# A change to a kernel

A Trainium2 kernel in Tile. Each change is traced through the code before it is run; then its result is given, and at the end why.

## The inputs

From the reference program:

~~~python
D_MODEL = 2048
BATCH = 1
SEQ = 256
DEPTH = 2
NORM_EPS = 1e-6
BLOCK = 128
LRU_WIDTH = 1024
LRU_BLOCKS = 8
LRU_BLOCK_DIM = LRU_WIDTH // LRU_BLOCKS
CONV_WIDTH = 4
LRU_C = 8.0
SWA_Q_HEADS = 16
SWA_KV_HEADS = 2
SWA_HEAD_DIM = 64
SWA_GROUP = SWA_Q_HEADS // SWA_KV_HEADS
SWA_WIDTH = SWA_Q_HEADS * SWA_HEAD_DIM
SWA_KV_WIDTH = SWA_KV_HEADS * SWA_HEAD_DIM
WINDOW = 128
EVEN_SPLITS = [LRU_WIDTH, LRU_WIDTH, SWA_WIDTH, SWA_KV_WIDTH, SWA_KV_WIDTH, SWA_WIDTH]
EVEN_IN = sum(EVEN_SPLITS)
EVEN_MIX = LRU_WIDTH + SWA_WIDTH
MLA_HEADS = 8
MLA_Q_RANK = 768
MLA_KV_RANK = 512
MLA_NOPE = 128
MLA_ROPE = 64
MLA_V = 128
MLA_WIDTH = MLA_HEADS * MLA_V
ROPE_THETA = 10000.0
DIFF_HEADS = 8
DIFF_QK = 64
DIFF_V = 2 * DIFF_QK
DIFF_QK_WIDTH = DIFF_HEADS * 2 * DIFF_QK
DIFF_WIDTH = DIFF_HEADS * DIFF_V
DIFF_LAYER_IDX = 1
DIFF_LAMBDA_INIT = 0.8 - 0.6 * math.exp(-0.3 * DIFF_LAYER_IDX)
ODD_IN = sum(ODD_SPLITS)
ODD_MIX = MLA_WIDTH + DIFF_WIDTH
GRID_W = 64
CTX_LEN = 256
def setup_inputs(seed=0):
    out = dict(first_inputs(seed))
    for name, value in second_inputs(seed + 1).items():
        if name != "x":
            out[name + "_2"] = value
    return out
def setup_inputs(seed=0):
    import zlib
    import numpy as np
    out = dict(_drawn_inputs(seed))
    spreads = {}
    factors = {'l0_gate_x_b': 8.0,
     'l0_gate_a_b': 8.0,
     'l0_sinks': 6.919,
     'l1_q_norm': 8.0,
     'l1_kv_norm': 8.0,
     'l1_lambda_q2': 4.414,
     'l1_lambda_k2': 3.03,
     'l1_subln': 4.736,
     'norm_w_2': 4.799,
     'final_norm_w_2': 2.816}
    for name, (base, spread) in spreads.items():
        noise = np.random.default_rng([zlib.crc32(name.encode()), seed]).standard_normal(out[name].shape)
        drawn = base * np.exp(spread * noise) if base else spread * noise
        out[name] = __import__('jax').numpy.asarray(drawn.astype(out[name].dtype))
    for name, factor in factors.items():
        out[name] = (out[name] * factor).astype(out[name].dtype)
    return out
~~~

## The kernel

This version passes the check below. Parts that the changes do not touch are left out, as marked.

~~~python
import math
import numpy as np
import concourse.bass as bass
import concourse.tile as tile
from concourse import mybir
F32 = mybir.dt.float32
F32R = mybir.dt.float32r
AF = mybir.ActivationFunctionType
ALU = mybir.AluOpType
AX = mybir.AxisListType
T = 256
EPS = 1e-6
NEG = -1.0e30
LAMBDA_INIT = 0.8 - 0.6 * math.exp(-0.3)
PAR = [
    ("g", 32), ("fg", 16), ("cw", 32), ("cb", 8), ("gxb", 8), ("gab", 8), ("lam", 8),
    ("qn", 6), ("kvn", 4), ("subln", 1), ("adab", 96), ("nw", 32), ("odw", 96),
    ("c", 16), ("cc", 16), ("sinks", 16), ("decay", 16),
]
PAR_OFF = {}
_o = 0
for _n, _w in PAR:
    PAR_OFF[_n] = _o
    _o += _w
PAR_W = _o
class Slots:
    def __init__(self, pool, tag, n):
        self.pool, self.tag = pool, tag
        self.free = [f"{tag}{i}" for i in range(n)]
        self.held = {}
        self.count = 0
    def take(self, shape, dt=F32):
        tag = self.free.pop(0)
        self.count += 1
        t = self.pool.tile(shape, dt, tag=tag, name=f"{tag}_{self.count}")
        self.held[id(t)] = (tag, t)
        return t
    def give(self, *tiles):
        for t in tiles:
            self.free.append(self.held.pop(id(t))[0])
class Task:
    def __init__(self, gen, prio):
        self.gen, self.prio, self.done, self.ready = gen, prio, False, 0.0
        self.link = None, 0.0
class Load:
    def __init__(self, k, eng, cost):
        self.k, self.eng, self.cost, self.at = k, eng, cost, 0.0
    def __getattr__(self, name):
        f = getattr(self.eng, name)
        def call(*a, **kw):
            o = kw["out"] if "out" in kw else a[0]
            n = 1
            for d in o.shape[1:]:
                n *= d
            k = self.k
            if k.last is not self:
                if k.last is not None:
                    self.at = max(self.at, k.chain + k.HOP)
                k.last = self
            self.at += self.cost(name, n, kw)
            k.chain = self.at
            return f(*a, **kw)
        return call
def dve_cost(name, n, kw):
    if name in ("tensor_copy", "tensor_scalar", "memset"):
        return 0.08 + n * 0.55e-3
    if name == "reciprocal":
        return 0.08 + n * 6.3e-3
    if name == "tensor_tensor_scan":
        return 0.08 + n * 2.1e-3
    if name in ("reduce_max", "reduce_sum"):
        return 0.08 + 1.05e-3 * (768 if name == "reduce_max" else 512)
    return 0.08 + n * 1.05e-3
def act_cost(name, n, kw):
    return 0.13 + n * 0.8e-3 + (1.3 if kw.get("func") in (AF.Sqrt, AF.Sigmoid) else 0.0)
def pe_cost(name, n, kw):
    if name == "transpose":
        return 0.11
    return max(n, 128) * (0.42e-3 if kw["lhsT"].dtype == F32R else 1.69e-3)
class Op:
    def __init__(self, k, nkt):
        self.k, self.nkt = k, nkt
        self.tiles = {}
    def need(self, kt):
        g = kt // 4
        if g not in self.tiles:
            self.tiles[g] = self.k.get(self.k.S8, [128, 2, 4, T], F32R)
        return self.tiles[g]
    def hi(self, kt):
        return self.tiles[kt // 4][:, 0, kt % 4, :]
    def lo(self, kt):
        return self.tiles[kt // 4][:, 1, kt % 4, :]
    def put(self, kt, z, n=2):
        t = self.need(kt)
        hi = t[:, 0, kt % 4:kt % 4 + n, :]
        self.k.A.copy(hi, z)
        self.k.V.tensor_sub(t[:, 1, kt % 4:kt % 4 + n, :], z, hi.bitcast(F32))
    def free(self):
        self.k.S8.give(*self.tiles.values())
        self.tiles = {}
class Chunk:
    def __init__(self, src, C, KT, banks, pre=None, sub_pre=None, post=None, tail=0):
        self.src, self.C, self.KT, self.banks = src, C, KT, banks
        self.pre, self.sub_pre, self.post, self.tail = pre, sub_pre, post, tail
class Rms:
    def __init__(self, k, acc):
        self.k, self.acc = k, acc
        self.n = 0
        self.ps = None
    def square(self, out, x, cols=None):
        if cols is None:
            self.k.A.activation(out=out, in_=x, func=AF.Square)
        else:
            for i, c in enumerate(cols):
                self.k.A.activation(out=out[:, i, :], in_=x[:, i, :], func=AF.Square, scale=c)
    def add(self, x, cols=None):
        first = self.n == 0
        self.n += 1
        sq = self.acc if first else self.k.ev()
        self.square(sq, x, cols)
        if not first:
            self.k.V.tensor_add(self.acc, self.acc, sq)
    def matmul(self, o, start, stop, n=2):
        for i in range(n):
            self.k.P.matmul(self.ps[:, 0:T], lhsT=self.k.ones, rhs=o[:, i, :], start=start and i == 0, stop=stop and i == n - 1)
    def fold(self):
        self.k.V.tensor_add(self.acc[:, 0, :], self.acc[:, 0, :], self.acc[:, 1, :])
    def sum_acc(self):
        self.ps = self.k.get(self.k.PB, [128, 512])
        self.matmul(self.acc, True, False, 1)
    def last(self, x, cols=None):
        self.lastsq = self.k.ev()
        for i in range(2):
            self.square(self.lastsq[:, i:i + 1, :], x[:, i:i + 1, :], None if cols is None else cols[i:i + 1])
    def sums(self):
        self.matmul(self.lastsq, False, True)
        return self.ps[:, 0:T]
    def rstd(self, out, n):
        self.k.rstd(out, self.sums(), n)
        self.k.PB.give(self.ps)
class Kern:
    LA = 3
    LAH = 4
    SQ = (8, 10, 14, 16)
    L0AH = 4
    TAIL = (1, 2, 1, 2, 3)
    RB = 4
    AHEAD = (3.0, 2.0)
    MARGIN = 0.3
    HOP = 0.0
    def __init__(self, tc, a, out, stop=None):
        self.tc, self.a, self.out, self.stop = tc, a, out, stop
        self.nc = tc.nc
        self.V, self.A, self.P = (
            Load(self, e, c) for e, c in ((tc.nc.vector, dve_cost), (tc.nc.scalar, act_cost), (tc.nc.tensor, pe_cost)))
        self.last, self.chain = None, 0.0
        self.pend = [], []
        self.tasks = []
        self.chunks = []
        self.dq = 0.0
        self.quiet = False
    def spawn(self, gen, prio=0):
        t = Task(gen, prio)
        self.tasks.append(t)
        self.tasks.sort(key=lambda x: x.prio)
        return t
    def ahead(self, prio):
        if self.quiet:
            return -1e9
        return self.AHEAD[0] if prio <= 0 else self.AHEAD[1]
    def round(self, forced=False, upto=99):
        moved = False
        for t in list(self.tasks):
            if t.prio > upto:
                break
            while True:
                if not forced:
                    late = max(self.V.at, self.A.at) - self.P.at
                    if late > self.ahead(t.prio) or t.ready > self.P.at - self.MARGIN:
                        break
                self.last, self.chain = t.link
                try:
                    c = next(t.gen)
                    t.link = self.last, self.chain
                except StopIteration:
                    t.done = True
                    self.tasks.remove(t)
                    moved = True
                    break
                if c is None:
                    break
                moved = True
                if forced or c != "go":
                    t.ready = max(self.chain, c) if c != "go" else 0.0
                    break
        return moved
    def force(self, cond, upto=99):
        while not cond():
            if not self.round(True, upto) and not self.round(True):
                raise RuntimeError("background work is stuck")
    def finish(self, *tasks):
        self.force(lambda: all(t.done for t in tasks), max(t.prio for t in tasks) if tasks else 0)
    def get(self, slots, shape, dt=F32):
        self.force(lambda: slots.free)
        return slots.take(shape, dt)
    def bget(self, slots, n, shape, dt=F32):
        while len(slots.free) < n:
            yield None
        return [slots.take(shape, dt) for _ in range(n)]
    def dma(self, out, in_):
        n = 4
        for d in out.shape:
            n *= d
        self.dq = max(self.dq, self.P.at) + n / 360e3
        self.nc.sync.dma_start(out=out, in_=in_)
        return self.dq + 3.0
    def ev(self):
        return self.evp.tile([128, 2, T], F32, tag="ev", name="ev")
    def add(self, *a, **kw):
        c = Chunk(*a, **kw)
        self.chunks.append(c)
        return c
    def run(self):
        subs, raws, off = [], [], 0
        for c in self.chunks:
            nr = ns = max(1, 1024 // c.C)
            for r0 in range(0, c.KT, nr):
                n = min(nr, c.KT - r0)
                raws.append([c, r0, n, None, off])
                off += 128 * n * c.C
                for s0 in range(r0, r0 + n, ns):
                    m = min(ns, r0 + n - s0)
                    subs.append([c, s0, m, len(raws) - 1, s0 + m == r0 + n, None, 0.0])
        def load(i):
            if i >= len(raws):
                return
            c, r0, n, _, o = raws[i]
            t = self.rawp.tile([128, n, c.C], F32, tag="raw", name="raw")
            self.dma(t.rearrange("p k c -> p (k c)"), self.a["stream"][o:o + 128 * n * c.C].rearrange("(p w) -> p w", p=128))
            raws[i][3] = t
        def split(i):
            if i >= len(subs):
                return
            c, s0, m, r, last = subs[i][:5]
            raw, r0 = raws[r][3], raws[r][1]
            src = raw[:, s0 - r0:s0 - r0 + m, :]
            hi = self.hip.tile([128, m, c.C], F32R, tag="hi", name="hi")
            lo = self.lop.tile([128, m, c.C], F32R, tag="lo", name="lo")
            free = subs[i - self.LA - 1][6] if i > self.LA else 0.0
            self.A.at = max(self.A.at, free)
            self.last = None
            self.A.copy(hi, src)
            self.V.tensor_sub(lo, src, hi.bitcast(F32))
            subs[i][5:7] = [(hi, lo), self.V.at]
            if last:
                load(r + self.RB)
        self.start(load)
        c = subs[0][0]
        c.pre()
        c.sub_pre(-self.L0AH, 2)
        split(0)
        c.sub_pre(-self.L0AH, 4)
        for i in range(1, self.LA):
            split(i)
        done = self.LA
        group = []
        for i in range(len(subs)):
            c, s0, m = subs[i][:3]
            self.cur = (self.chunks.index(c), s0)
            def splits():
                nonlocal done
                while done <= i + self.LA:
                    split(done)
                    done += 1
            if not c.sub_pre and not group:
                splits()
            if s0 == 0 and c.pre and i:
                c.pre()
            if c.sub_pre:
                c.sub_pre(s0, m)
                splits()
            self.last = None
            if s0 == 0:
                c.ps = [self.psp.tile([128, 512], F32, tag="mm", name="mm") for _ in c.banks]
            last = s0 + m == c.KT
            if not group:
                group = [i]
                while c.tail and s0 + c.tail * m >= c.KT and group[-1] + 1 < len(subs) and subs[group[-1] + 1][0] is c:
                    group.append(group[-1] + 1)
                self.P.at = max([self.P.at] + [subs[g][6] for g in group])
                end = subs[group[-1]][1] + subs[group[-1]][2] == c.KT
                for ps, (entries, evac) in zip(c.ps, c.banks):
                    for ei, e in enumerate(entries):
                        for g in group:
                            self.products(c, ps, ei, e, *subs[g][1:3], *subs[g][5])
                    if end:
                        evac(ps)
                        self.last = None
                for g in group:
                    subs[g][6] = self.P.at
            if i == group[-1]:
                group = []
            if last:
                self.last = None
                self.settle()
                self.last = None
                if c.post:
                    c.post()
            self.quiet = c.tail and s0 + 3 * m >= c.KT
            self.round()
        self.force(lambda: not self.tasks)
        self.end()
    @staticmethod
    def wsrc(name, r0, c0, C):
        return name, r0, ((c0, C),)
    def products(self, c, ps, ei, e, s0, m, hi, lo):
        for j in range(m):
            kt = s0 + j
            if e[0] == "S":
                _, c0, op, o0 = e
                w = slice(c0, c0 + 128)
                passes = ((hi[:, j, w], op.hi(kt)), (hi[:, j, w], op.lo(kt)), (lo[:, j, w], op.hi(kt)))
                o = ps[:, o0:o0 + T]
            else:
                _, c0, n, op, tok, o0 = e
                w = slice(c0, c0 + n)
                tk = slice(tok * 128, tok * 128 + 128)
                xh, xl = op.hi(kt)[:, tk], op.lo(kt)[:, tk]
                passes = ((xh, hi[:, j, w]), (xh, lo[:, j, w]), (xl, hi[:, j, w]))
                o = ps[:, o0:o0 + n]
            for pi, (l, r) in enumerate(passes):
                self.P.matmul(
                    o, lhsT=l, rhs=r,
                    start=kt == 0 and ei == 0 and pi == 0,
                    stop=kt == c.KT - 1 and pi == 2,
                    skip_group_check=True,
                )
    def v2(self, ps):
        return ps.rearrange("p (a t) -> p a t", a=2)
    def rstd(self, out, sums, n):
        self.A.activation(out=out, in_=sums, func=AF.Sqrt, scale=1.0 / n, bias=self.eps)
        self.V.reciprocal(out, out)
    def spread(self, out, r):
        for t in range(2):
            self.P.matmul(out[:, t * 128:t * 128 + 128], lhsT=r[:, t:t + 1].to_broadcast([128, 128]), rhs=self.ident, start=True, stop=True)
    def build(self):
        tc = self.tc
        from contextlib import ExitStack
        with ExitStack() as ctx:
            def pool(name, bufs, **kw):
                return ctx.enter_context(tc.tile_pool(name=name, bufs=bufs, **kw))
            PS = bass.MemoryType.PSUM
# ... lines 353 to 365 left out
    def phases(self):
        self.phase_l0()
        if self.stop != "l0":
            self.phase_l1()
            if self.stop != "l1":
                self.phase_e()
                if self.stop != "e":
                    self.phase_o()
    @classmethod
    def plan(cls):
        k = cls.__new__(cls)
        k.V = k.A = k.P = k.nc = k.a = k.stop = None
        k.chunks, k.acol = [], [None] * 3
        k.phases()
        return [(c.src, c.C, c.KT) for c in k.chunks]
    def par(self, name, i=0, n=1):
        o = PAR_OFF[name] + i
        return self.par_t[:, o:o + n]
    def consts(self):
        t = lambda name, shape, dt=F32: self.cp.tile(shape, dt, name=name)
# ... lines 386 to 411 left out
        def load_x(c0, c1):
            for t in range(2):
                nc.sync.dma_start(out=xs[t][:, c0:c1], in_=a["x"][t * 128:(t + 1) * 128, c0:c1])
# ... lines 415 to 428 left out
    def turn(self, kt):
        V, A, P = self.V, self.A, self.P
        while self.turned < min(kt, 16):
# ... lines 432 to 438 left out
            self.turned += 2
            if self.turned in self.SQ:
                i = self.SQ.index(self.turned)
                t, q = i % 2, i // 2
                A.activation(out=self.waste[:, 0:1024], in_=self.xs[t][:, q * 1024:(q + 1) * 1024], func=AF.Square, accum_out=self.sm0[:, 2 * t + q:2 * t + q + 1])
# ... lines 444 to 446 left out
    def first_norm(self):
        V, A, P = self.V, self.A, self.P
# ... lines 449 to 459 left out
    def sqrt_table(self):
        self.A.activation(out=self.junk, in_=self.eps, func=AF.Sqrt)
    def x2(self, kt, n=2):
        return self.xT[kt // 8][:, kt % 8:kt % 8 + n, :]
    def small_setup(self):
        V, A = self.V, self.A
# ... lines 466 to 506 left out
    def make_h(self, op, xof, gcol, rstd, shift=None):
        V, A = self.V, self.A
        st = {"n": 0, "z": {}}
        def first(k):
            z = st["z"][k] = self.ev()
            x = xof(k)
            t = op.need(k)
            for j in range(2):
                V.scalar_tensor_tensor(z[:, j, :], x[:, j, :], gcol(k + j), rstd, op0=ALU.mult, op1=ALU.mult)
            if shift is None:
                A.copy(t[:, 0, k % 4:k % 4 + 2, :], z)
            else:
                for j in range(2):
                    A.activation(out=t[:, 0, (k + j) % 4, :], in_=z[:, j, :], func=AF.Identity, bias=shift(k + j))
        def second(k):
            z, t = st["z"].pop(k), op.need(k)
            hi = t[:, 0, k % 4:k % 4 + 2, :].bitcast(F32)
            lo = t[:, 1, k % 4:k % 4 + 2, :]
            if shift is None:
                V.tensor_sub(lo, z, hi)
            else:
                for j in range(2):
                    V.scalar_tensor_tensor(lo[:, j, :], z[:, j, :], shift(k + j), hi[:, j, :], op0=ALU.add, op1=ALU.subtract)
        def upto(kt):
            while st["n"] < 18 and st["n"] - 2 < kt:
                k = st["n"]
                if k < 16:
                    first(k)
                if k:
                    second(k - 2)
                st["n"] += 2
# ... lines 538 to 540 left out
        def upto(kt):
            while st["n"] < min(kt, 16):
                k = st["n"]
                x, t = self.x2(k), op.need(k)
                for j in range(2):
                    self.A.mul(t[:, 0, (k + j) % 4, :], x[:, j, :], gcol(k + j))
                for j in range(2):
                    hi, lo = t[:, 0, (k + j) % 4, :].bitcast(F32), t[:, 1, (k + j) % 4, :]
                    self.V.scalar_tensor_tensor(lo, x[:, j, :], gcol(k + j), hi, op0=ALU.mult, op1=ALU.subtract)
                st["n"] += 2
        return upto
    def scaled(self, out, ps, n=2):
        r = self.rst[0][:, None, :].to_broadcast([128, 2, T]) if n == 2 else self.rst[0]
        self.V.tensor_tensor(out=out, in0=self.v2(ps) if n == 2 else ps[:, 0:T], in1=r, op=ALU.mult)
    def gate(self, ps, o, op, kt, raw=False, done=None):
        V, A = self.V, self.A
# ... lines 557 to 566 left out
        def second():
            V.scalar_tensor_tensor(z, z, 1.0, o, op0=ALU.add, op1=ALU.mult)
            A.copy(hi, z)
            if done:
                done()
        def third():
            V.tensor_sub(lo, z, hi.bitcast(F32))
        self.pend[0].append(second)
        self.pend[1].append(third)
    def settle(self):
        for fs in self.pend:
            for f in fs:
                f()
            fs.clear()
    def S(self, *cols_ops):
        return [("S", c0, op, i * T) for i, (c0, op) in enumerate(cols_ops)]
    def attn(self, score, mask, scale, sinks, mix, pv, deps=()):
        V, A, P = self.V, self.A, self.P
# ... lines 585 to 643 left out
    def phase_l0(self):
        V, A, P = self.V, self.A, self.P
# ... lines 646 to 650 left out
        def pre0():
            st["make"] = self.make_raw(h, lambda k: self.par("g", k))
            st["lx"] = self.S8.take([128, 8, T])
        def pre_sub(s0, m):
            self.turn(s0 + m + self.L0AH)
            st["make"](s0 + m + self.L0AH)
        def ev_lx(kt):
            def f(ps):
                self.finish(self.norm0)
                self.scaled(st["lx"][:, kt:kt + 2, :], ps)
            return f
# ... lines 662 to 725 left out
        def post_lx0():
            st["lru"] = self.spawn(lru(), -1)
        def post_lx():
            st["lx1"] = True
            self.setup = self.spawn(self.small_setup(), -2)
            self.spawn_ada_first()
            st["q"] = self.get(self.S8, [128, 8, T])
# ... lines 733 to 748 left out
            def score(ps):
                q, k = st["q"], st["kd"][g]
                for o, n in ((0, 128), (128, 256)):
                    for e in range(2):
                        b = slice(64 * e, 64 * e + 64)
                        P.matmul(ps[e][:, o:o + n], lhsT=q[b, j, o:o + 128], rhs=k[b, 0:n], start=True, stop=True)
            def pv(t, ps):
                c = slice(64 * g, 64 * g + 64)
                v = st["vt"]
                for i, o, x in ((0, 0, True), (0, 128, False), (1, 128, True)):
                    for e in range(2):
                        b = slice(64 * e, 64 * e + 64)
                        P.matmul(ps[b, o:o + 128], lhsT=v[:, i, c], rhs=t[:, e, o + 128 * i:o + 128 * i + 128], start=i == 0, stop=x)
# ... lines 762 to 766 left out
        def ev_q(kt):
            def f(ps):
                self.scaled(st["q"][:, kt:kt + 2, :], ps)
                if kt == 0:
                    st["o"] = self.get(self.S8, [128, 8, T])
                    st["swa"] = []
                for j in (kt, kt + 1):
                    st["swa"].append(self.spawn(swa(j)))
            return f
        def ev_lg(kt):
            def f(ps):
                self.finish(st["lru"])
                self.gate(ps, st["hl"][:, kt:kt + 2, :], ya, kt, True, kt == 6 and (lambda: self.S8.give(st["hl"])))
            return f
        def swa_free():
            self.S8.give(st["o"], st["q"])
            self.S4.give(st["kx"])
        def ev_sg(kt):
            def f(ps):
                self.finish(*st["swa"][kt:kt + 2])
                self.gate(ps, st["o"][:, kt:kt + 2, :], ya, 8 + kt, True, kt == 6 and swa_free)
            return f
        def two(c0, k0, ev, op, **kw):
            self.add(self.wsrc(w, 0, c0 + k0 * 128, 512), 512, 16,
                     [(self.S((0, op), (128, op)), ev(k0)), (self.S((256, op), (384, op)), ev(k0 + 2))], **kw)
# ... lines 792 to 838 left out
    def phase_l1(self):
        V, A, P = self.V, self.A, self.P
# ... lines 841 to 845 left out
        def pre0():
            st["norm"] = self.spawn(norm(), -3)
            st["cq"] = self.S8.take([128, 6, T])
            st["ckv"] = self.S8.take([128, 4, T])
            st["rq"], st["rkv"] = Rms(self, self.acc[0]), Rms(self, self.acc[1])
# ... lines 851 to 865 left out
        def ev_c(name, kt, rms, last):
            def f(ps):
                self.finish(st["norm"])
                x = st[name][:, kt:kt + 2, :]
                self.scaled(x, ps)
                (st[rms].last if last else st[rms].add)(x)
            return f
        def swap_rope(dst, raw, cos, sin, quads):
            t = self.ev()
            for s, d, n in quads:
                V.tensor_tensor(out=t[d:d + n, 0, :], in0=raw[s:s + n], in1=sin[s:s + n], op=ALU.mult)
            V.tensor_tensor(out=dst, in0=raw, in1=cos, op=ALU.mult)
            V.tensor_add(dst, dst, t[:, 0, :])
        QUADS = [(0, 32, 32), (32, 0, 32), (64, 96, 32), (96, 64, 32)]
        def ev_kr(ps):
            q = st["qrx"]
            raw = self.ev()
            self.scaled(raw[:, 0, :], ps, 1)
            swap_rope(q[:, 4, :], raw[:, 0, :], q[:, 5, :], q[:, 6, :], QUADS)
# ... lines 885 to 904 left out
            def f():
                st["n" + name] = self.spawn(task(), -2)
            return f
        def ev_qn(hp):
            def f(ps):
                if hp == 0:
                    st["qn"] = self.get(self.S8, [128, 8, T])
                A.copy(st["qn"][:, 2 * hp:2 * hp + 2, :], self.v2(ps))
            return f
        def ev_qr(hp):
            def f(ps):
                q = st["qrx"]
                raw = self.ev()
                A.copy(raw[:, 0, :], ps[:, 0:T])
                swap_rope(q[:, hp, :], raw[:, 0, :], q[:, 5, :], q[:, 6, :], QUADS)
            return f
        def ev_kn(hp):
            def f(ps):
                if hp == 0:
                    st["kn"] = self.get(self.S8, [128, 8, T])
                A.copy(st["kn"][:, 2 * hp:2 * hp + 2, :], self.v2(ps))
            return f
        def mla(hp):
            def score(ps):
                qn, kn, q = st["qn"], st["kn"], st["qrx"]
                for o, n in ((0, 128), (128, 256)):
                    for e in range(2):
                        hd = 2 * hp + e
                        P.matmul(ps[e][:, o:o + n], lhsT=qn[:, hd, o:o + 128], rhs=kn[:, hd, 0:n], start=True, stop=False)
                    for e in range(2):
                        b = slice(64 * e, 64 * e + 64)
                        P.matmul(ps[e][:, o:o + n], lhsT=q[b, hp, o:o + 128], rhs=q[b, 4, 0:n], start=False, stop=True)
            def pv(t, ps):
                v = st["v"]
                for e in range(2):
                    c = slice((2 * hp + e) * 128, (2 * hp + e) * 128 + 128)
                    o = e * T
                    P.matmul(ps[:, o:o + 128], lhsT=v[:, 0, c], rhs=t[:, e, 0:128], start=True, stop=True)
                    P.matmul(ps[:, o + 128:o + 256], lhsT=v[:, 0, c], rhs=t[:, e, 128:256], start=True, stop=False)
                    P.matmul(ps[:, o + 128:o + 256], lhsT=v[:, 1, c], rhs=t[:, e, 256:384], start=False, stop=True)
# ... lines 945 to 951 left out
        def ev_v(hp):
            def f(ps):
                if hp == 0:
                    st["v"] = self.get(self.S8, [128, 2, 1024])
                    st["oc"] = self.get(self.S8, [128, 8, T])
                    st["mla"] = []
                A.copy(st["v"][:, :, hp * 256:hp * 256 + 256], self.v2(ps))
                st["mla"].append(self.spawn(mla(hp)))
            return f
        def ev_dv(tok, c):
            def f(ps):
                if (tok, c) == (0, 0):
                    st["dv"] = self.get(self.S8, [128, 2, 1024])
                A.mul(st["dv"][:, tok, c * 512:c * 512 + 512], ps, st["rt"][:, tok:tok + 1])
                if (tok, c) == (1, 1):
                    self.SM.give(st["rt"])
            return f
        def ev_d(name, kt):
            def f(ps):
                if kt == 0:
                    st[name] = self.get(self.S8, [128, 8, T])
                self.scaled(st[name][:, kt:kt + 2, :], ps)
            return f
# ... lines 975 to 979 left out
                def score(ps):
                    q, k = st["dq"], st["dk"]
                    for o, n in ((0, 128), (128, 256)):
                        for e in range(2):
                            b = slice(64 * e, 64 * e + 64)
                            P.matmul(ps[e][:, o:o + n], lhsT=q[b, hd, o:o + 128], rhs=k[b, hd, 0:n], start=True, stop=True)
                def pv(t, ps):
                    v = st["dv"]
                    c = slice(hd * 128, hd * 128 + 128)
                    P.matmul(ps[:, 0:128], lhsT=t[:, 0, 0:128], rhs=v[:, 0, c], start=True, stop=True)
                    P.matmul(ps[:, 128:256], lhsT=t[:, 0, 128:256], rhs=v[:, 0, c], start=True, stop=False)
                    P.matmul(ps[:, 128:256], lhsT=t[:, 0, 256:384], rhs=v[:, 1, c], start=False, stop=True)
# ... lines 992 to 1012 left out
        def ev_dk(kt):
            g = ev_d("dk", kt)
            def f(ps):
                g(ps)
                if kt == 0:
                    st["od"] = self.get(self.S8, [128, 8, T])
                    st["diff"] = []
                st["diff"].append(self.spawn(diff(kt // 2)))
            return f
        def ev_mg(kt):
            def f(ps):
                self.finish(*st["mla"])
                self.gate(ps, st["oc"][:, kt:kt + 2, :], y, kt, True, kt == 6 and (lambda: self.S8.give(st["oc"])))
            return f
        def ev_dg(kt):
            def f(ps):
                self.finish(st["diff"][kt // 2])
                self.gate(ps, st["od"][:, kt:kt + 2, :], y, 8 + kt, True,
                          kt == 6 and (lambda: self.S8.give(st["dq"], st["dk"], st["dv"], st["od"])))
            return f
        def dv(c):
            add(src(w, 0, 4416 + c * 512, 512), 512, 16, [([("M", 0, 512, h, t, 0)], ev_dv(t, c)) for t in range(2)])
        S = self.S
        add, src = self.add, self.wsrc
        def tables():
            q = st["qrx"] = self.get(self.S8, [128, 7, T])
            self.nc.sync.dma_start(out=q[:, 5:7, :], in_=a["c_rope1"].rearrange("p (a t) -> p a t", a=2))
            self.spawn(self.lambdas(), prio=1)
# ... lines 1041 to 1069 left out
        def post_out0():
            self.ctx_t = self.spawn(self.ctx_norm(), prio=1)
        self.chunks[n0].post = post_out0
    def ctx_src(self, q):
        return self.a["ctx_2"][:, q * 512:(q + 1) * 512].rearrange("(t p) c -> p t c", p=128)
    def ctx_norm(self):
        V, A = self.V, self.A
# ... lines 1077 to 1088 left out
    def lambdas(self):
        V, A = self.V, self.A
# ... lines 1091 to 1101 left out
    def phase_e(self):
        V, A, P = self.V, self.A, self.P
# ... lines 1104 to 1133 left out
        def post0():
            st["x1"] = self.spawn(x1())
            self.ada_t1 = self.spawn(self.ada_all([(0, c, (0,)) for c in range(8, 12)] + [(1, c, (0,)) for c in range(8)]), prio=5)
        def x1():
            V.reciprocal(self.rst[0], self.rst[0])
            yield 0
            for kt in range(0, 16, 2):
                x = self.x2(kt)
                for j in range(2):
                    V.scalar_tensor_tensor(x[:, j, :], x[:, j, :], self.par("fg", kt + j), self.rst[0], op0=ALU.mult, op1=ALU.mult)
                yield 0
        def ev_u(G, tok):
            def f(ps):
                if tok == 0:
                    st["u", G] = self.get(self.S4, [128, 2, 512])
                A.copy(st["u", G][:, tok, :], ps)
            return f
        def ev_gb(G, kt):
            def f(ps):
                if kt == 0:
                    st["sg", G] = self.get(self.S4, [128, 4, T])
                p = self.v2(ps)
                o = st["sg", G][:, kt:kt + 2, :]
                A.activation(out=o, in_=p, func=AF.Tanh, scale=0.5)
                V.scalar_tensor_tensor(o, o, 1.0, p, op0=ALU.add, op1=ALU.mult)
                if kt == 2:
                    st["four"].append(self.spawn(fourier(G)))
            return f
# ... lines 1162 to 1208 left out
        def pre_outb():
            self.finish(st["x1"], *st["four"])
            st["hc"] = self.spawn(make_hc(), prio=-1)
# ... lines 1212 to 1215 left out
            def fetch(q):
                (z,) = yield from self.bget(self.S4, 1, [128, 2, 512])
                tiles[q] = z, self.dma(z, self.ctx_src(q))
# ... lines 1219 to 1242 left out
        def pre_2():
            self.finish(st["hc"])
            self.xd = self.dram.tile([2, 128, 8 * T], F32, name="xd")
            for i in range(2):
                self.nc.sync.dma_start(out=self.xd[i], in_=self.xT[i].rearrange("p k t -> p (k t)"))
            self.S8.give(*self.xT)
            tab = st["tab2"] = self.get(self.S4, [128, 896])
            self.nc.sync.dma_start(out=tab, in_=a["c_ret"])
            st["ret"] = []
        def ev_qk(p, i):
            def f(ps):
                if i == 0:
                    st["qk", p] = self.get(self.S8, [128, 6, T])
                dst = st["qk", p][:, 2 * i:2 * i + 2, :]
                if i == 0:
                    A.copy(dst, self.v2(ps))
                else:
                    A.mul(dst, self.v2(ps), 128 ** -0.5)
            return f
        def ev_vv(p, i):
            def f(ps):
                if i == 0:
                    st["v", p] = self.get(self.S8, [128, 4, 512])
                A.copy(st["v", p][:, i, :], ps)
                if i == 3:
                    st["ret"].append(self.spawn(retention(p)))
            return f
        def retention(p):
# ... lines 1271 to 1287 left out
            R = tab[:, 0:384]
# ... lines 1289 to 1343 left out
        def ev_ga(p, i):
            def f(ps):
                self.finish(st["ret"][p])
                self.gate(ps, st["o", p][:, i], ya, 4 * p + 2 * i, False, i == 1 and (lambda: self.S4.give(st["o", p])))
            return f
        def pre_outa():
            hc_h_free()
            self.xT = [self.get(self.S8, [128, 8, T]) for _ in range(2)]
            for i in range(2):
                self.nc.sync.dma_start(out=self.xT[i].rearrange("p k t -> p (k t)"), in_=self.xd[i])
            self.S4.give(st["tab2"])
        def hc_h_free():
            h.free()
# ... lines 1357 to 1365 left out
        def ga(p):
            add(src(w, 0, 4096 + 512 * p, 512), 512, 16, [(S((0, h), (128, h)), ev_ga(p, 0)), (S((256, h), (384, h)), ev_ga(p, 1))])
# ... lines 1368 to 1379 left out
    def phase_o(self):
        V, A, P = self.V, self.A, self.P
# ... lines 1382 to 1386 left out
        def pre0():
            self.finish(self.ada_t1)
            V.scalar_tensor_tensor(ac[2], self.ada[1, 0][:, 1, :], 1.0, self.par("nw", 16, 16), op0=ALU.add, op1=ALU.mult)
            self.rmss[0].rstd(self.rst[0], 2048)
            st["make"] = self.make_h(h, self.x2, lambda k: ac[2][:, k:k + 1], self.rst[0], shift=lambda k: self.ada[1, 0][:, 0, k:k + 1])
        def post0():
            self.ada_t2 = self.spawn(gate_row(), prio=5)
        def gate_row():
            for c in range(4):
                yield from self.ada_gen(1, 8 + c, (0,), self.row_end(c))
        def ev_cg(b, kt):
            def f(ps):
                if kt == 0:
                    st["c", b] = self.get(self.S4, [128, 4, T])
                    st["z", b] = self.get(self.S4, [128, 4, T])
                A.copy(st["z", b][:, kt:kt + 2, :], self.v2(ps))
            return f
        def ev_xt(b, kt):
            def f(ps):
                zz = st["z", b][:, kt:kt + 2, :]
                V.tensor_tensor(out=zz, in0=self.v2(ps), in1=zz, op=ALU.mult)
                cw = lambda i, j: self.par("odw", 32 * i + 4 * b + j)
                for j in range(kt, kt + 2):
                    A.mul(st["c", b][:, j, :], st["z", b][:, j, :], cw(1, j))
                for j in range(kt, kt + 2):
                    z, c = (st[n, b][:, j, :].rearrange("p (r w) -> p r w", w=64) for n in "zc")
                    V.scalar_tensor_tensor(c[:, :, 1:], z[:, :, :63], cw(0, j), c[:, :, 1:], op0=ALU.mult, op1=ALU.add)
                    V.scalar_tensor_tensor(c[:, :, :63], z[:, :, 1:], cw(2, j), c[:, :, :63], op0=ALU.mult, op1=ALU.add)
                if kt == 2:
                    self.S4.give(st["z", b])
            return f
        def ev_bg(b, kt):
            def f(ps):
                c = st["c", b][:, kt:kt + 2, :]
                V.tensor_tensor(out=c, in0=self.v2(ps), in1=c, op=ALU.mult)
            return f
        def ev_g(b, kt):
            def f(ps):
                self.gate(ps, st["c", b][:, kt:kt + 2, :], y, 4 * b + kt, False, kt == 2 and (lambda: self.S4.give(st["c", b])))
            return f
        def to_tokens():
            xt = st["xtok"]
            for t in range(2):
                for q in range(4):
                    (ps,) = yield from self.bget(self.PB, 1, [128, 512])
                    for j in range(4):
                        P.transpose(ps[:, j * 128:j * 128 + 128], self.x2(4 * q + j, 1)[:, 0, t * 128:t * 128 + 128], self.ident)
                    yield 0
                    A.copy(xt[t][:, q * 512:q * 512 + 512], ps)
                    self.PB.give(ps)
            self.S8.give(*self.xT)
            yield 0
        def pre_out():
            h.free()
            st["fw"] = self.get(self.S8, [128, 2048])
            self.nc.sync.dma_start(out=st["fw"], in_=a["fw"])
            st["xtok"] = [self.get(self.S8, [128, 2048]) for _ in range(2)]
            st["tok"] = self.spawn(to_tokens())
            st["ss"] = self.SM.take([128, 32])
# ... lines 1446 to 1493 left out
    def ada_gen(self, l, chunk, vecs, end=None):
        V, P = self.V, self.P
# ... lines 1496 to 1532 left out
    def ada_pe(self, l, chunk):
        V, A, P = self.V, self.A, self.P
# ... lines 1535 to 1568 left out
    def ada_first(self):
        while not self.setup.done:
            yield None
        for c in range(8):
            yield from self.ada_pe(0, c)
    def ada_all(self, jobs):
        for l, chunk, vecs in jobs:
            yield from self.ada_gen(l, chunk, vecs)
    def spawn_ada_first(self):
        self.ada_t0 = self.spawn(self.ada_first(), prio=5)
    def dump(self):
        self.nc.sync.dma_start(out=self.out.rearrange("(k p) t -> p k t", p=128)[:, 0:8], in_=self.xT[0])
        self.nc.sync.dma_start(out=self.out.rearrange("(k p) t -> p k t", p=128)[:, 8:16], in_=self.xT[1])
    def end(self):
        if self.stop:
            self.dump()
# ... lines 1585 to 1609 left out
def pack(i):
    f = np.float32
    cols = lambda v: np.asarray(v, f).reshape(-1, 128).T
    rep = lambda v: np.broadcast_to(np.asarray(v, f).reshape(1, -1), (128, np.asarray(v).size))
    parts = {
        "g": cols(i["norm_gains"]), "fg": cols(i["final_norm_gain"]), "cw": cols(i["l0_conv_w"]), "cb": cols(i["l0_conv_b"]),
        "gxb": cols(i["l0_gate_x_b"]), "gab": cols(i["l0_gate_a_b"]), "lam": cols(i["l0_lru_lambda"]),
        "qn": cols(i["l1_q_norm"]), "kvn": cols(i["l1_kv_norm"]), "subln": cols(i["l1_subln"]),
        "adab": cols(i["ada_b_2"]), "nw": cols(i["norm_w_2"]), "odw": cols(i["conv_w_2"]),
        "c": cols(i["c_2"]), "cc": cols(i["c_ctx_2"]), "sinks": rep(i["l0_sinks"]), "decay": rep(i["ret_decay_logit_2"]),
    }
    return np.ascontiguousarray(np.concatenate([parts[n] for n, _ in PAR], 1))
def stream(i):
    out = []
    for (name, r0, parts), C, KT in Kern.plan():
        w = np.asarray(i[name])
        w = w.reshape(w.shape[-2:])[r0:r0 + 128 * KT]
        w = np.concatenate([w[:, c0:c0 + n] for c0, n in parts], 1).reshape(KT, 128, C)
        nr = max(1, 1024 // C)
        for k in range(0, KT, nr):
            out.append(w[k:k + nr].transpose(1, 0, 2).reshape(-1))
    return np.concatenate(out)
# ... lines 1632 to 1651 left out
def kernel(**inputs):
# ... lines 1653 to 1657 left out
    for n, v in host.items():
        feed["in_" + n] = v
        aps[n] = nc.dram_tensor("in_" + n, v.shape, F32, kind="ExternalInput").ap()
    out = nc.dram_tensor("out", (T, 2048), F32, kind="ExternalOutput").ap()
# ... lines 1662 to 1666 left out
~~~

## The check

Each version is built for the chip and then run in the instruction-level simulator with its race detector on. The run must end, and the outputs must be finite and agree with the reference within bounds. A version can fail by a data race, a semaphore race, a deadlock, NaN or inf, wrong values, a read of memory that it has not written, or a refusal by the build. The simulator fills memory that was never written with NaN and refuses most reads of bytes that still belong to an earlier tile. Tile gives a tile its slot at its first write; tiles of one tag take their slots in the order in which the code first writes them, while other ready work may be reordered; a deadlock over slots is found when the kernel is built. The race detector takes semaphore waits and drains, with what follows from them, as order. Queue order serves between TensorE's matmuls and transposes, except in the row-tile case below; on another engine it does not order a compute instruction's write after an earlier compute instruction's read, whatever the distance. It also counts as data races, when nothing orders them, two engines on one PSUM bank and 32-partition quadrant, reads included; two matmuls from different row tiles of one tiling mode into one bank and quadrant; and two Pool instructions in which different Q7 cores both read or both write the same 16 partitions, the cores being counted from each operand's start partition. A wait on an engine's compute instruction covers its earlier compute instructions. Most reads of SBUF or PSUM bytes last written under another tensor's name are refused, padding included.

## Change 1, to the kernel above

~~~diff
--- before.py
+++ after.py
@@ -141,8 +141,8 @@
 class Kern:
     LA = 3
     LAH = 4
-    SQ = (8, 10, 14, 16)
-    L0AH = 4
+    SQ = (8, 10, 12, 16)
+    L0AH = 6
     TAIL = (1, 2, 1, 2, 3)
     RB = 4
     AHEAD = (3.0, 2.0)
~~~

### Trace

1. The diff has one hunk with two constants.
- `SQ` (8, 10, 14, 16) → (8, 10, 12, 16): it changes the value of `self.turned` at which `turn` issues the third Square. That Square reads `xs[t][:, q*1024:(q+1)*1024]` and writes `waste[:, 0:1024]` and a column of `sm0`.
- `L0AH` 4 → 6: it enters `pre_sub` (`self.turn(s0 + m + self.L0AH)`, `st["make"](s0 + m + self.L0AH)`) and the two opening calls `c.sub_pre(-self.L0AH, 2)` and `c.sub_pre(-self.L0AH, 4)` in `run`. It touches `xT`, the S8 tiles of `h` and whatever PSUM `turn` uses.

2. Opening calls. `pre_sub(-6, 2)` gives -6 + 2 + 6 = 2 and `pre_sub(-6, 4)` gives 4. `L0AH` cancels, so these two calls emit the same instructions as before.

3. Main loop. The `two` chunks have C = 512, so ns = 1024 // 512 = 2 and m = 2, with KT = 16. The first chunk's `add` call is not printed, so m = 2 is assumed. The argument is s0 + 8.
- s0 = 0: 8 (was 6). s0 = 2: 10. s0 = 4: 12. s0 = 6: 14. s0 = 8: 16 (was 14).
- s0 = 14: 22.
Can 22 run past the end? `while self.turned < min(kt, 16)` and `while st["n"] < min(kt, 16)` both clamp it. The largest k is 14, reading `xT[1][:, 6:8, :]`, which is in range.

4. Does `make` read `x2(k)` before `turn` writes it? In `pre_sub`, `turn` comes first with the same argument, so `turned` ≥ `st["n"]` at every trip. At s0 = 0, `turn` goes 4 → 8 and `upto` handles k = 4 and 6. `products` at s0 needs `op.hi(kt)` for kt ≤ s0 + 1, and `upto` has already made up to s0 + 7. The producer is traced further ahead of its reader than before.

5. S8 demand. `op.need(k)` takes one tile per group `kt // 4`: four tiles for 16 k-tiles.
- Group 1 is taken at s0 = 0 in both versions.
- Group 2 (k = 8) moves from s0 = 4 to s0 = 2. Group 3 (k = 12) moves from s0 = 8 to s0 = 6.
The peak count is unchanged, and `h` is not freed inside this chunk. `get` calls `force(lambda: slots.free)`, so a shortage runs background tasks first. Taking a slot one sub earlier could change which tag `free.pop(0)` hands out, and each tag is tracked by Tile through `pool.tile`.

6. `SQ` mapping. `turned` steps by 2, so it visits 8, 10, 12, 14 and 16, and each entry fires once.
- i = 0 at 8: t = 0, q = 0, `sm0` column 0.
- i = 1 at 10: t = 1, q = 0, column 2.
- i = 2 at 12 (was 14): t = 0, q = 1, column 1.
- i = 3 at 16: t = 1, q = 1, column 3.
All four columns are still written, in the same order, and the last one at `turned` = 16. Slices, engine and operands are the same as before.

7. Does the third Square read `xs[0][:, 1024:2048]` before it is loaded? This depends on when `load_x(c0, c1)` is traced. `load_x` is defined before `turn`, in the block after `consts`, and writes both t halves for a column range. Its calls (lines 415 to 428) and the body of `turn` (432 to 438) are left out. The printed branch inside `turn` holds no load. If the loads were traced before the loop, the read has its writer earlier in the trace and Tile places the wait on the DMA. A load of columns 1536 to 2048 traced between `turned` 12 and 14 would break this, but no printed line does that.

8. Neighbours of the moved Square on ScalarE. It writes `waste[:, 0:1024]` after the Square at 10 wrote the same bytes. The instructions near it include the `A.mul` writes into `h` tiles and `A.copy(hi, src)` from `split`. The write-after-write on `waste` is an access to one tile inside the TileContext, so Tile supplies its semaphore; queue order is not relied on. Each `accum_out` goes to a separate `sm0` column.

9. `norm0` and `first_norm`. Lines 444 to 446 and 449 to 459 are left out. `ev_lx` calls `self.finish(self.norm0)` at the end of the chunk. `turned` reaches 16 at s0 = 8 instead of s0 = 10, so anything tied to that point comes one sub earlier, still after the fourth Square in trace order.

10. Slot order. `split` and its `raw`, `hi` and `lo` tags follow `LA` and `RB`, which are unchanged. `splits()` still follows `c.sub_pre`. The `mm` tiles are first written by `products` at s0 = 0, after `turn(8)`. The estimates `A.at`, `V.at` and `P.at` shift, so `round` may interleave tasks differently, with data order held by `finish`, `force` and `bget`.

11. Weighing. No printed line leads to a fault, and both constants only move existing instructions earlier. The riskiest new access is the Square at `turned` = 12 on `xs[0][:, 1024:2048]`. It reads bytes written by `load_x`, and no printed line of `turn` defers that load. Overrun is closed by `min(kt, 16)`. The remaining possibilities are an unwritten read from an unseen late load, then a slot deadlock from changed interleaving. The forecast is a pass.

Verdict before the run: it passes the check (chance of passing: 86 in 100).

### Result

The version passed the check.

## Why change 1 passed

A near version read memory that it had not written, or went out of bounds:

~~~text
RuntimeError: Attempt to read data for sbuf tensor sm0_1_140 (id: 40) accessed memory that's partially uninitialized
~~~

From that version to this one:

~~~diff
--- before.py
+++ after.py
@@ -142,6 +142,6 @@
     LA = 3
     LAH = 4
-    SQ = (8, 8, 16, 16)
-    L0AH = 4
+    SQ = (8, 10, 12, 16)
+    L0AH = 6
     TAIL = (1, 2, 1, 2, 3)
     RB = 4
~~~

The place most open to a fault is `SQ`. The rule comes from the code: `if self.turned in self.SQ` and `i = self.SQ.index(self.turned)` issue one Square per value of `turned`, and `index` returns the first match. All four `sm0` columns `2 * t + q` are written only if the four entries are distinct values that `turned` takes. With (8, 10, 12, 16), i = 0, 1, 2, 3 fire and write columns 0, 2, 1, 3.

The near version had (8, 8, 16, 16). `index(8)` is 0 and `index(16)` is 2, so only columns 0 and 1 are written. Columns 2 and 3, both for t = 1, get no Square. The message names a partly uninitialized read of `sm0_1_140`, which fits. It does not name the reader; that is likely `first_norm` or the left-out end of `turn`.

`L0AH` = 6 cancels in the opening `sub_pre` calls (2 and 4), and `min(kt, 16)` clamps it in `turn` and in `upto`, so it only moves work earlier. No run of `L0AH` = 6 with the repeated entries is shown; the starting kernel, with `L0AH` = 4 and the distinct entries (8, 10, 14, 16), passes, so the failure of the near version comes from `SQ` alone. The pass is a simulator result and settles nothing about the chip.

The trace in hindsight. Step 6 decided it: distinct `SQ` entries, with columns 0, 2, 1, 3 all written. Steps 3, 4, 5, 9 and 10 assumed m = 2 for the first chunk, whose `add` call is left out. Steps 7 and 9 rested on left-out lines of `load_x`, `turn` and `first_norm`. Step 11 ranked the read of `xs[0][:, 1024:2048]` as riskiest without a printed line to close it; the near version shows that full coverage of `sm0` was the sharper risk. The pass settles, for the simulator, the doubts about a late load and a slot deadlock.

To carry over. When a tuple of trigger points is looked up with `in` and `.index`, list the values the counter takes and check that every entry is distinct and reached, so that each column it selects is written before it is read.
